# A change to a kernel

A Trainium2 kernel in Tile for eight cores. Each change is traced through the code before it is run; then its result is given, and at the end why.

## The inputs

From the reference program:

~~~python
D_MODEL = 1024
BATCH = 1
SEQ = 256
DEPTH = 2
GRID_W = 64
CTX_LEN = 256
NA_HEADS = 8
HEAD_DIM = 64
NA_WIDTH = NA_HEADS * HEAD_DIM
WIN_H_MAX = 8
WIN_W = 16
QBLK_W = 16
KBLK_W = QBLK_W + WIN_W
ROPE_THETA = 100.0
HY_WIDTH = 512
HY_ORDER = 2
HY_SHORT = 3
HY_BANDS = 16
HY_EMB = 1 + 2 * HY_BANDS
HY_FILTER_HIDDEN = 64
HY_SIN_FREQ = 1.0
HY_MAX_DECAY = math.log(1e-2) / 0.3
HY_MIN_DECAY = math.log(1e-2) / 1.5
N_BRANCH = 2
IN_COLS = 3 * NA_WIDTH + (HY_ORDER + 1) * HY_WIDTH + N_BRANCH * D_MODEL
N_GROUPS = 4
EXPERTS_PER_GROUP = 8
N_EXPERTS = N_GROUPS * EXPERTS_PER_GROUP
TOP_K = 2
D_EXPERT = 256
EPS = 1e-6
F32 = jnp.float32
kernel_name = 'hybrid_natten_hyena_hmoe_block'
_drawn_inputs = setup_float32
def setup_float32(seed: int = 0) -> dict:
    key = jax.random.key(0)
    ks = list(jax.random.split(key, 40))
    cnt = [0]
    def nrm(shape, scale):
        k = ks[cnt[0]]
        cnt[0] += 1
        return scale * jax.random.normal(k, shape, F32)
    D = D_MODEL
    G, E, F = N_GROUPS, EXPERTS_PER_GROUP, D_EXPERT
    return {
        'x': nrm((BATCH, SEQ, D), 1.0),
        'c': nrm((BATCH, D), 1.0),
        'ctx': nrm((BATCH, CTX_LEN, D), 1.0),
        'c_ctx': nrm((D,), 1.0),
        'ada_w': nrm((DEPTH, D, 6 * D), 0.5 * D ** -0.5),
        'ada_b': nrm((DEPTH, 6 * D), 0.02),
        'norm_mix': 1.0 + nrm((DEPTH, D), 0.05),
        'norm_ffn': 1.0 + nrm((DEPTH, D), 0.05),
        'w_in': nrm((DEPTH, D, IN_COLS), D ** -0.5),
        'q_norm': 1.0 + nrm((DEPTH, HEAD_DIM), 0.05),
        'k_norm': 1.0 + nrm((DEPTH, HEAD_DIM), 0.05),
        'rpb': nrm((DEPTH, NA_HEADS, 2 * WIN_H_MAX - 1, 2 * WIN_W - 1), 0.1),
        'short_w': nrm((DEPTH, HY_SHORT, (HY_ORDER + 1) * HY_WIDTH), 0.5),
        'short_b': nrm((DEPTH, (HY_ORDER + 1) * HY_WIDTH), 0.02),
        'flt_w1': nrm((DEPTH, HY_EMB, HY_FILTER_HIDDEN), HY_EMB ** -0.5),
        'flt_b1': nrm((DEPTH, HY_FILTER_HIDDEN), 0.1),
        'flt_w2': nrm((DEPTH, HY_FILTER_HIDDEN, HY_FILTER_HIDDEN), HY_FILTER_HIDDEN ** -0.5),
        'flt_b2': nrm((DEPTH, HY_FILTER_HIDDEN), 0.1),
        'flt_w3': nrm((DEPTH, HY_FILTER_HIDDEN, 2 * HY_ORDER * HY_WIDTH), HY_FILTER_HIDDEN ** -0.5),
        'hy_skip': nrm((DEPTH, HY_ORDER, HY_WIDTH), 1.0),
        'w_br_a': nrm((DEPTH, NA_WIDTH, D), NA_WIDTH ** -0.5),
        'w_br_b': nrm((DEPTH, HY_WIDTH, D), HY_WIDTH ** -0.5),
        'w_out': nrm((DEPTH, D, D), D ** -0.5),
        'w_group': nrm((DEPTH, D, G), D ** -0.5),
        'b_group': nrm((DEPTH, G), 0.01),
        'w_router': nrm((DEPTH, D, G * E), D ** -0.5),
        'b_router': nrm((DEPTH, G * E), 0.01),
        'moe_w1': nrm((DEPTH, G, E, D, F), D ** -0.5),
        'moe_w3': nrm((DEPTH, G, E, D, F), D ** -0.5),
        'moe_w2': nrm((DEPTH, G, E, F, D), F ** -0.5),
    }
def setup_float32(seed=0):
    import zlib
    import numpy as np
    out = dict(_drawn_inputs(seed))
    spreads = {}
    factors = {'q_norm': 8.0,
     'k_norm': 8.0,
     'rpb': 23.03,
     'short_b': 6.476,
     'flt_b1': 5.444,
     'flt_b2': 4.581,
     'b_group': 7.448,
     'b_router': 5.667}
    for name, (base, spread) in spreads.items():
        noise = np.random.default_rng([zlib.crc32(name.encode()), seed]).standard_normal(out[name].shape)
        drawn = base * np.exp(spread * noise) if base else spread * noise
        out[name] = jnp.asarray(drawn.astype(out[name].dtype))
    for name, factor in factors.items():
        out[name] = (out[name] * factor).astype(out[name].dtype)
    return out
def setup_inputs():
    return {k: jnp.asarray(v).astype(jnp.bfloat16) for k, v in setup_float32(0).items()}
~~~

## The kernel

This version passes the check below. Parts that the changes do not touch are left out, as marked.

~~~python
import math
import numpy as np
import ml_dtypes
import concourse.bass as bass
from concourse import mybir
from concourse.kernels.custom_comms.mesh import tile_mesh_allgather_device, tile_mesh_alltoall_device
BF = mybir.dt.bfloat16
HF = mybir.dt.float16
F32 = mybir.dt.float32
U32 = mybir.dt.uint32
ACT = mybir.ActivationFunctionType
ALU = mybir.AluOpType
AX = mybir.AxisListType
G = [list(range(8))]
EPS = 1e-6
CORES = ("core_a", "core_b", "hbm")
def input_shard_spec():
    return {
        "ada_w": (None, None, CORES),
        "ada_b": (None, CORES),
        "rpb": (None, CORES, None, None),
        "moe_w1": (None, None, CORES, None, None),
        "moe_w3": (None, None, CORES, None, None),
        "moe_w2": (None, None, CORES, None, None),
    }
def _consts():
    bf = ml_dtypes.bfloat16
    c = {}
    t = np.arange(256)
    w = 2 * np.pi * (t + 0.5) / 512.0
    ang = np.outer(t, w)
    C, S = np.cos(ang), np.sin(ang)
# ... lines 33 to 37 left out
    tt = pos / 255.0
    ww = 2 * np.pi * pos / 256.0
    f = np.linspace(1e-4, 15, 16)
    z = np.concatenate([tt[:, None], np.cos(f[None] * ww[:, None]), -np.sin(f[None] * ww[:, None])], -1)
    c["zT"] = np.ascontiguousarray(z.T).astype(np.float32)
    dmin, dmax = math.log(1e-2) / 1.5, math.log(1e-2) / 0.3
    deltas = np.abs(np.linspace(dmin, dmax, 512))
    dec = np.exp(-tt[:, None] * deltas[None])
# ... lines 46 to 62 left out
    m = np.tile(m[::-1], (2, 4))
# ... lines 64 to 77 left out
def kernel(tc, ins, outs):
    nc = tc.nc
    out = outs[0]
    V, A, PE, GP, SP = nc.vector, nc.scalar, nc.tensor, nc.gpsimd, nc.sync
    C = {k: nc.inline_tensor(v, name="c_" + k) for k, v in _consts().items()}
# ... lines 83 to 90 left out
    def ps(shape, dt=F32):
        return psp.tile(shape, dt, name="ps", tag="ps")
    def ct(shape, dt, name):
        return const.tile(shape, dt, name=name)
    def load_const(name, shape, dt, eng):
        t = ct(shape, dt, "k_" + name)
        eng.dma_start(out=t[:], in_=C[name][:])
        return t
    def gate(dst, src):
        GP.tensor_copy(dst, src)
    W = {}
    def warm(x, n):
        w = min(512, x.shape[1])
        p = ps([128, w])
        for _ in range(n):
            PE.matmul(p[:], x[:, 0:128], x[:, 0:w], start=True, stop=True)
    ENG = mybir.EngineType
# ... lines 108 to 110 left out
    def load_ada(l, after=None):
        t = wp.tile([128, 8, 768], BF, name="ada%d" % l, tag="wo")
        if after is not None:
            gate(t[0:1, 0, 0:1], after)
        for q in range(2):
            SP.dma_start(out=t[:, q * 4:(q + 1) * 4, :], in_=ins["ada_w"][l, q * 512:(q + 1) * 512, :].rearrange("(k p) c -> p k c", p=128))
        W["ada", l] = t
    def win_piece(l, g):
        src = ins["w_in"][l].rearrange("(k p) c -> p k c", p=128)
        t = W["win", l]
        if g < 6:
            SP.dma_start(out=t[:, :, g * 64:(g + 1) * 64], in_=src[:, :, bass.ds(pid * 64 + g * 512, 64)])
        else:
            g -= 6
            SP.dma_start(out=t[:, :, 384 + g * 128:512 + g * 128], in_=src[:, :, bass.ds(pid * 128 + 3072 + g * 1024, 128)])
    def alloc_win(l):
        W["win", l] = wp.tile([128, 8, 640], BF, name="win%d" % l, tag="win")
    def rsqrt_act(dst, mean):
        A.activation(dst, mean, ACT.Ln, bias=eps[:])
        A.activation(dst, dst, ACT.Exp, scale=-0.5)
    def ln_exp_tables():
        tc.keep_in_program_order(A.preload_act_table_set("natural_log_exp_and_others"))
    def rsqrt(dst, mean):
        V.tensor_scalar(dst, mean, EPS, None, ALU.add)
        GP.tensor_tensor(dst, dst, mhalf[:, 0:dst.shape[1]], ALU.pow)
    eps = ct([128, 1], F32, "eps")
    V.memset(eps[:], EPS)
    mhalf = ct([128, 4], F32, "mhalf")
    V.memset(mhalf[:], -0.5)
    rowsA = ct([32, 128], BF, "rowsA")
    rowsB = ct([64, 128], BF, "rowsB")
    V.memset(rowsB[:], 0.0)
    onesb = ct([128, 128], BF, "onesb")
    V.memset(onesb[:], 1.0)
    iota1h = ct([128, 64], HF, "iota1h")
    onesf = ct([128, 128], F32, "onesf")
    V.memset(onesf[:], 1.0)
    SP.dma_start(out=rowsA[0:8, :], in_=ins["c"][0].rearrange("(k p) -> k p", p=128))
    A.dma_start(out=rowsA[8:16, :], in_=ins["c_ctx"].rearrange("(k p) -> k p", p=128))
    identb = load_const("identb", [128, 128], BF, A)
    A.dma_start(out=rowsA[16:28, :], in_=ins["ada_b"].rearrange("l (j p) -> (l j) p", p=128))
    identh = load_const("identh", [128, 128], HF, A)
    xt = []
    for s, nm in enumerate(("x", "ctx")):
        t = big.tile([128, 2, 1024], BF, name="xt%d" % s, tag=("yp0", "cwb")[s])
        SP.dma_start(out=t[:], in_=ins[nm][0].rearrange("(i p) d -> p i d", p=128))
        xt.append(t)
    load_ada(0)
    zT = load_const("zT", [33, 256], F32, GP)
    fw1 = ct([33, 2, 64], BF, "fw1b")
    GP.dma_start(out=fw1[:], in_=ins["flt_w1"].rearrange("l k c -> k l c"))
    fb = ct([64, 2, 2], BF, "fb")
    for j in range(2):
        GP.dma_start(out=fb[:, j, :], in_=ins["flt_b%d" % (j + 1)].rearrange("l p -> p l"), allow_slow_non_contiguous=True)
    fw2 = ct([64, 2, 64], BF, "fw2b")
    GP.dma_start(out=fw2[:], in_=ins["flt_w2"].rearrange("l k c -> k l c"))
    GP.dma_start(out=rowsB[0:16, :], in_=ins["norm_mix"].rearrange("l (k p) -> (l k) p", p=128))
    GP.dma_start(out=rowsB[16:32, :], in_=ins["norm_ffn"].rearrange("l (k p) -> (l k) p", p=128))
    swr = ins["short_w"].rearrange("l k c -> (l k) c")
    for row, c0, off in ((32, 0, 0), (32, 64, 512), (38, 64, 1024)):
        SP.dma_start(out=rowsB[row:row + 6, c0:c0 + 64], in_=swr[:, bass.ds(pid * 64 + off, 64)])
    for row, c0, off in ((44, 0, 0), (44, 64, 512), (46, 64, 1024)):
        SP.dma_start(out=rowsB[row:row + 2, c0:c0 + 64], in_=ins["short_b"][:, bass.ds(pid * 64 + off, 64)])
    alloc_win(0)
    for g in range(3):
        win_piece(0, g)
    wr = ct([128, 2, 8, 40], BF, "wr")
    br = ct([1, 2, 40], BF, "br")
    V.memset(wr[:, :, :, 4:8], 0.0)
    V.memset(br[:, :, 4:8], -1e30)
    ss0 = ct([128, 4], F32, "ss0")
    xh = big.tile([128, 8, 2, 256], HF, name="xh", tag="ev")
    fw1f = ct([33, 2, 64], F32, "fw1f")
    fbf = ct([64, 2, 2], F32, "fbf")
    fw2f = ct([64, 2, 64], F32, "fw2f")
    FH = ct([64, 2, 256], F32, "FH")
    TB = ct([128, 48], F32, "TB")
    MA, MOD = {}, {}
    def x_square(n):
        sq = wk.tile([128, 1024], BF, name="sq0", tag="sq0", bufs=2)
        A.activation(sq[:], xt[n // 2][:, n % 2, :], ACT.Square, scale=1.0 / 32, accum_out=ss0[:, n:n + 1])
    def x_scale(n):
        xn = wk.tile([128, 1024], HF, name="xn0", tag="xn0", bufs=2)
        V.tensor_scalar(xn[:], xt[n // 2][:, n % 2, :], ss0[:, n:n + 1], None, ALU.mult)
        return xn
    def x_turn(n, xn):
        pt = ps([128, 8, 128], HF)
        for k in range(8):
            PE.transpose(pt[:, k, :], xn[:, k * 128:(k + 1) * 128], identh[:])
        (V.tensor_copy if n % 2 == 0 else A.copy)(xh[:, :, n // 2, (n % 2) * 128:(n % 2 + 1) * 128], pt[:])
    def mod_mm(l, k0, k1):
        p = ps([128, 6, 2])
        for j in range(6):
            for k in range(k0, k1):
                PE.matmul(p[:, j], W["ada", l][:, k, j * 128:(j + 1) * 128], csil[:, :, k], start=(k == k0), stop=(k == k1 - 1))
        return p
    def mod_bias(l):
        return TA[:, 16 + 6 * l:22 + 6 * l].unsqueeze(2).to_broadcast([128, 6, 2])
    def mod_tiles(l):
        MA[l] = ct([128, 8, 12], F32, "moda%d" % l)
        return ct([128, 6, 2], F32, "modc%d" % l), MA[l]
    def mod_finish(l):
        m = MA[l][:].rearrange("p r (j s) -> p (r j) s", s=2)
        r = {}
        for w, (ish, isc, nm) in enumerate(((0, 1, "1"), (3, 4, "2"))):
            a = ct([128, 8, 2], F32, "A%s%d" % (nm, l))
            V.scalar_tensor_tensor(a[:], m[:, isc * 8:isc * 8 + 8, :], 1.0,
                                   TB[:, w * 16 + l * 8:w * 16 + l * 8 + 8].unsqueeze(2).to_broadcast([128, 8, 2]), ALU.add, ALU.mult)
            r["A" + nm] = a[:]
            r["B" + nm] = m[:, ish * 8:ish * 8 + 8, :]
            if l == 0 and w == 0:
                yield r
        g1 = ct([128, 8, 2], F32, "G1h%d" % l)
        V.tensor_scalar(g1[:], m[:, 16:24, :], 0.5, None, ALU.mult)
        r["G1"] = g1[:]
        r["G2"] = m[:, 40:48, :]
        MOD[l] = r
        yield r
    MG = 12582912.0
    def filter_mm(j, rhs):
        p = ps([64, 2, 256])
        for l in range(2):
            PE.matmul(p[:, l], (fw1f, fw2f)[j][:, l, :], rhs(l), start=True, stop=True)
        x = wk.tile([64, 2, 256], F32, name="fx", tag="u1")
        for l in range(2):
            V.tensor_scalar(x[:, l], p[:, l], fbf[:, j, l:l + 1], None, ALU.add)
        return x
    def filter_red1(x, eng):
        km = big.tile([64, 2, 256], F32, name="fk", tag="nxa")
        eng.tensor_scalar(km[:], x[:], 1.0 / (2 * math.pi), MG, ALU.mult, ALU.add)
        return km
    def filter_red2(x, km, eng):
        eng.tensor_scalar(km[:], km[:], MG, -2 * math.pi, ALU.subtract, ALU.mult)
        eng.tensor_tensor(x[:], x[:], km[:], ALU.add)
        eng.tensor_scalar(x[:], x[:], 3.1415925, -3.1415925, ALU.min, ALU.max)
    e0 = ExitStack()
    mc0, ma0 = mod_tiles(0)
    cc0 = e0.enter_context(tc.collective(replica_groups=G, shared_outs=[ma0[:]], sems=1))
    pA = ps([128, 32], BF)
    PE.transpose(pA[:, 0:28], rowsA[0:28, :], identb[0:28, 0:28])
    TA = ct([128, 28], F32, "TA")
    V.tensor_copy(TA[:], pA[:, 0:28])
    x_square(0)
    th = ct([128, 16], F32, "cth")
    A.activation(th[:], TA[:, 0:16], ACT.Tanh, scale=0.5)
    V.tensor_scalar(th[:], th[:], 1.0, 0.5, ALU.add, ALU.mult)
    csil = ct([128, 2, 8], BF, "csil")
    V.tensor_tensor(csil[:].rearrange("p s k -> p (s k)"), th[:], TA[:, 0:16], ALU.mult)
    V.tensor_copy(fw1f[:], fw1[:])
    for n in range(1, 4):
        x_square(n)
    rsqrt(ss0[:, 0:2], ss0[:, 0:2])
    xn0, xn1 = x_scale(0), x_scale(1)
    V.tensor_copy(fbf[:], fb[:])
    fx = filter_mm(0, lambda l: zT[:])
    rsqrt(ss0[:, 2:4], ss0[:, 2:4])
    km = filter_red1(fx, GP)
    p = mod_mm(0, 0, 4)
    V.tensor_tensor(mc0[:], p[:], mod_bias(0), ALU.add)
    x_turn(0, xn0)
    xn2 = x_scale(2)
    p = mod_mm(0, 4, 8)
    V.tensor_tensor(mc0[:], p[:], mc0[:], ALU.add)
    inc = cc0.remote_dma_broadcast_einops(ma0[:], mc0[:].rearrange("p j s -> p (j s)"), remote_sem=cc0.sems[0], repeat="R p f -> S p R f")
    cc0.wait_inc(cc0.sems[0], inc, acquire=[ma0[:]])
    e0.close()
    fw3 = ct([64, 2, 4, 64], BF, "fw3b")
    gate(fw3[0:1, 0, 0, 0:1], mc0[0:1, 0, 0:1])
    filter_red2(fx, km, GP)
    x_turn(1, xn1)
    xn3 = x_scale(3)
    pB = ps([128, 64], BF)
    PE.transpose(pB[:, 0:48], rowsB[0:48, :], identb[0:48, 0:48])
    V.tensor_copy(TB[:], pB[:, 0:48])
    x_turn(2, xn2)
    x_turn(3, xn3)
    V.tensor_copy(fw2f[:], fw2[:])
    mf0 = mod_finish(0)
    m0 = next(mf0)
    h0 = big.tile([128, 8, 2, 256], HF, name="h0", tag="h0")
    for s in range(2):
        for k in range(8):
            a, b = m0["A1"][:, k, s:s + 1], m0["B1"][:, k, s:s + 1]
            if k in ((1, 4, 6), (2, 5))[s]:
                A.activation(h0[:, k, s, :], xh[:, k, s, :], ACT.Identity, scale=a, bias=b)
            else:
                V.tensor_scalar(h0[:, k, s, :], xh[:, k, s, :], a, b, ALU.mult, ALU.add)
    def qkv_mm(pq, pv, win, hl, s):
        for i in range(2):
            for k in range(8):
                PE.matmul(pq[:, s, i, :], hl(k, s, i), win[:, k, 0:128], start=(k == 0), stop=(k == 7))
            for k in range(8):
                PE.matmul(pv[:, s, i, :], hl(k, s, i), win[:, k, 128:192], start=(k == 0), stop=(k == 7))
    def hl0(k, s, i):
        return h0[:, k, s, i * 128:(i + 1) * 128]
    A.activation(FH[:], fx[:], ACT.Sin)
    pqv = ps([128, 2, 2, 128]), ps([128, 2, 2, 64])
    qkv_mm(*pqv, W["win", 0], hl0, 0)
    fx = filter_mm(1, lambda l: FH[:, l, :])
    filter_red2(fx, filter_red1(fx, V), V)
    A.activation(FH[:], fx[:], ACT.Sin)
    A.preload_act_table_set("natural_log_exp_and_others")
    qkv_mm(*pqv, W["win", 0], hl0, 1)
    pro.close()
    next(mf0)
    for l in range(2):
        SP.dma_start(out=fw3[:, l], in_=ins["flt_w3"][l].rearrange("k (a c) -> k a c", a=4)[:, :, bass.ds(pid * 64, 64)])
    decay = ct([128, 2, 2, 64], F32, "decay")
    SP.dma_start(out=decay[:], in_=C["decay"][:, :, :, bass.ds(pid * 64, 64)])
    dftf = load_const("dftf", [128, 2, 2, 256], BF, SP)
    for g in range(3, 6):
        win_piece(0, g)
    fpack = load_const("fpack", [128, 228], F32, SP)
    identf, iota4, iotae, iota1 = fpack[:, 0:128], fpack[:, 128:132], fpack[:, 132:164], fpack[:, 164:228]
    rope = load_const("rope", [128, 2, 2, 2, 64], F32, SP)
    gnb = ct([128, 2, 2, 64], BF, "gnb")
    SP.dma_start(out=gnb[:, :, 0, :], in_=ins["q_norm"][:, :].partition_broadcast(128))
    SP.dma_start(out=gnb[:, :, 1, :], in_=ins["k_norm"][:, :].partition_broadcast(128))
    gnf = ct([128, 2, 2, 64], F32, "gnf")
    V.tensor_scalar(gnf[:, :, 0, :], gnb[:, :, 0, :], 0.125, None, ALU.mult)
    V.tensor_copy(gnf[:, :, 1, :], gnb[:, :, 1, :])
    V.tensor_copy(iota1h[:], iota1)
    bpack = load_const("bpack", [128, 1792], BF, SP)
    tri = bpack[:, 1664:1792]
    dfti = bpack[:, 0:1024].rearrange("p (a i f) -> p a i f", a=2, i=2)
    flip = bpack[:, 1024:1152]
    mask = bpack[:, 1152:1664].rearrange("p (i c) -> p i c", i=2)
    skip = ct([128, 2, 2, 64], BF, "skip")
    SP.dma_start(out=skip[:].rearrange("p l o c -> p (l o) c"),
                 in_=ins["hy_skip"].rearrange("l o c -> (l o) c")[:, bass.ds(pid * 64, 64)].partition_broadcast(128))
    for g in range(6, 8):
        win_piece(0, g)
    def load_bias(l):
        bias = ct([128, 2, 256], BF, "bias%d" % l)
        rp = ins["rpb"]
        for qr in range(4):
            i, h = qr // 2, qr % 2
            base = rp[l, 0, 0, 0:1]
            src = bass.AP(base.tensor, base.offset + (7 - qr) * 31 + 15 - 63, [[1, 64], [31, 4], [1, 64]])
            SP.dma_start(out=bias[h * 64:(h + 1) * 64, i, :].rearrange("p (r c) -> p r c", r=4), in_=src)
        V.tensor_tensor(bias[:], bias[:], mask, ALU.min)
        W["bias", l] = bias
    load_bias(0)
    xo = big.tile([64, 1024], BF, name="xo", tag="yr1")
    SP.dma_start(out=xo[0:32, :], in_=ins["x"][0, bass.ds(pid * 32, 32), :])
    SP.dma_start(out=xo[32:64, :], in_=ins["ctx"][0, bass.ds(pid * 32, 32), :])
    def load_wab(l):
        wab = wp.tile([128, 8, 1024], BF, name="wab%d" % l, tag="wab")
        SP.dma_start(out=wab[0:64], in_=ins["w_br_a"][l].rearrange("(r p) d -> p r d", p=64))
        SP.dma_start(out=wab[64:128], in_=ins["w_br_b"][l].rearrange("(r p) d -> p r d", p=64))
        W["wab", l] = wab
    def load_wo(l, after=None):
        wo = wp.tile([128, 8, 1024], BF, name="wo%d" % l, tag="wo")
        for q in range(2):
            if after is not None and q == 0:
                gate(wo[0:1, 0, 0:1], after)
            SP.dma_start(out=wo[:, q * 4:(q + 1) * 4, :], in_=ins["w_out"][l, q * 512:(q + 1) * 512, :].rearrange("(k p) d -> p k d", p=128))
        W["wo", l] = wo
    def load_w13(l, e, after=None):
        for nm in ("w1", "w3"):
            w = wp.tile([128, 8, 256], BF, name="%s_%d_%d" % (nm, l, e), tag=nm, bufs=4)
            if after is not None and nm == "w1":
                gate(w[0:1, 0, 0:1], after)
            SP.dma_start(out=w[:], in_=ins["moe_" + nm][l, e, 0].rearrange("(k p) f -> p k f", p=128))
            W[nm, l, e] = w
    def load_w2(l, e, after=None):
        w2 = wp.tile([128, 2, 1024], BF, name="w2_%d_%d" % (l, e), tag="w2", bufs=4)
        if after is not None:
            gate(w2[0:1, 0, 0:1], after)
        SP.dma_start(out=w2[:], in_=ins["moe_w2"][l, e, 0].rearrange("(k p) d -> p k d", p=128))
        W["w2", l, e] = w2
# ... lines 382 to 390 left out
    FK = {}
    def filter_rest(l):
        w3 = ct([64, 256], F32, "fw3%d" % l)
        V.tensor_copy(w3[:], fw3[:, l].rearrange("p a c -> p (a c)"))
        h2 = FH[:, l]
        p3 = ps([128, 2, 2, 128])
        for i in range(2):
            PE.matmul(p3[:, i], h2[:, i * 128:(i + 1) * 128], w3[:], start=True, stop=True)
        hh = wk.tile([128, 2, 2, 2, 64], F32, name="fhh", tag="u1")
        for o in range(2):
            V.tensor_tensor(hh[:, :, :, o, :], p3[:].rearrange("p l d (o c) -> p l d o c", o=2)[:, :, :, o, :], decay[:], ALU.mult)
        ab = big.tile([128, 2, 2, 128], F32, name="fab", tag="nxa")
# ... lines 403 to 406 left out
        inv = big.tile([128, 128], F32, name="finv", tag="finv")
        V.tensor_scalar(inv[:], pn[:], EPS, None, ALU.add)
        V.reciprocal(inv[:], inv[:])
        SD = big.tile([128, 2, 2, 128], BF, name="fsd", tag="nsq")
        h4 = hh[:].rearrange("p l d o c -> p l d (o c)")
        GP.tensor_tensor(SD[:, 0], h4[:, :, 0], h4[:, :, 1], ALU.add)
        V.tensor_tensor(SD[:, 1], h4[:, :, 0], h4[:, :, 1], ALU.subtract)
        K = ct([128, 2, 2, 2, 64], F32, "K%d" % l)
        Kv = K[:].rearrange("p a j o c -> p a j (o c)")
# ... lines 416 to 420 left out
        V.tensor_tensor(K[:].rearrange("p a j o c -> p (a j) (o c)"), pk[:].rearrange("p a j c -> p (a j) c"),
                        inv[:].unsqueeze(1).to_broadcast([128, 4, 128]), ALU.mult)
        GP.tensor_tensor(Kv[:, 0], Kv[:, 0], skip[:, l].rearrange("p o c -> p (o c)").unsqueeze(1).to_broadcast([128, 2, 128]), ALU.add)
        FK[l] = K
    xres = big.tile([128, 8, 2, 32], F32, name="xres")
    ard = big.tile([128, 8, 2, 64], BF, name="ard")
    GP.memset(ard[:], 0.0)
    hev = None
    for l in range(2):
        last = l == 1
        ns = 1 if last else 2
        T = 32 * ns
        N = 8 * T
        win = W["win", l]
        if l == 0:
            hl = hl0
            def hr(k):
                return h0[:, k, :, :]
        else:
            hc = big.tile([128, 8, 2, 8, 32], HF, name="hc", tag="h0")
            for k in range(8):
                (V.tensor_copy if k % 2 == 0 else A.copy)(hc[:, k], hev[:, :, k].rearrange("p r s t -> p s r t"))
            def hl(k, s, i):
                return hc[:, k, s, 4 * i:4 * i + 4, :].rearrange("p r t -> p (r t)")
            def hr(k):
                return hev[:, :, k, 0, :]
        ah = big.tile([128, 8, ns, 32], BF, name="ah%d" % l, tag="ah")
        gs = big.tile([128, 8, 2, ns, 32], BF, name="gs%d" % l, tag="gs")
        gr = big.tile([128, 8, 2, ns * 32], BF, name="gr%d" % l, tag="gr")
        HV = {}
        def hyena_proj():
            scf = TB[:, 32:48]
            pu = ps([128, ns, 256])
            for k in range(8):
                PE.matmul(pu[:].rearrange("p s t -> p (s t)"), win[:, k, 192:320], hr(k), start=(k == 0), stop=(k == 7))
            pu2 = ps([128, ns, 256])
            for k in range(8):
                PE.matmul(pu2[64:128].rearrange("p s t -> p (s t)"), win[:, k, 320:384], hr(k), start=(k == 0), stop=(k == 7))
            u1 = big.tile([128, ns, 256], F32, name="u1_%d" % l, tag="u1")
            u1b = big.tile([64, ns, 256], BF, name="u1b_%d" % l, tag="u1b")
            u2 = big.tile([128, ns, 256], F32, name="u2_%d" % l, tag="u2")
            for (dst, src, sl, lo) in ((u1, pu, 0, 0), (u2, pu2, 1, 64)):
                tap = lambda i: TB[lo:, 32 + sl * 6 + l * 3 + i:33 + sl * 6 + l * 3 + i]
                A.activation(dst[lo:], src[lo:], ACT.Identity, scale=tap(1), bias=TB[lo:, 44 + sl * 2 + l:45 + sl * 2 + l])
                V.scalar_tensor_tensor(dst[lo:, :, 1:256], src[lo:, :, 0:255], tap(0), dst[lo:, :, 1:256], ALU.mult, ALU.add)
                V.scalar_tensor_tensor(dst[lo:, :, 0:255], src[lo:, :, 1:256], tap(2), dst[lo:, :, 0:255], ALU.mult, ALU.add)
                if sl == 0:
                    A.copy(u1b[:], u1[0:64])
            HV["u"] = (u1, u1b, u2)
        def hyena():
            u1, u1b, u2 = HV["u"]
            K = FK[l]
            z, zlo = u1b, 0
            for o in range(2):
# ... lines 475 to 478 left out
                zt = wk.tile([128, 2, ns, 64], BF, name="zt", tag="zt")
                A.copy(zt[:], pz[:])
                yield
                pf = ps([128, 2, 2, ns, 64])
# ... lines 483 to 488 left out
                prod = wk.tile([128, 2, 2, 2, ns, 64], BF, name="prod", tag="prod")
# ... lines 490 to 493 left out
                XW = wk.tile([128, 2, 2, ns, 64], BF, name="XW", tag="XW")
                V.tensor_tensor(XW[:, 0], prod[:, 0, :, 0], prod[:, 1, :, 1], ALU.subtract)
                V.tensor_tensor(XW[:, 1], prod[:, 1, :, 0], prod[:, 0, :, 1], ALU.add)
                yield
                pc = ps([128, ns, 256])
# ... lines 499 to 505 left out
                if o == 0:
                    z1 = wk.tile([128, ns, 256], BF, name="z1", tag="z1")
                    V.tensor_tensor(z1[64:128], pc[64:128], u1[64:128], ALU.mult)
                    z, zlo = z1, 64
                else:
                    for s in range(ns):
                        V.tensor_tensor(ah[64:128, :, s, :], pc[64:128, s, :].rearrange("p (a t) -> p a t", t=32),
                                        u2[64:128, s, :].rearrange("p (a t) -> p a t", t=32), ALU.mult)
                yield
        AT = {}
        def qkv():
            pq = ps([128, 2, 2, 128])
            pv = ps([128, 2, 2, 64])
            for s in range(2):
                qkv_mm(pq, pv, win, hl, s)
            AT["p"] = (pq, pv)
        def attn_norm():
            pq, pv = AT["p"]
            pf = pq[:].rearrange("p s i (a d) -> p (s i a) d", a=2)
            sq = wk.tile([128, 8, 64], F32, name="sqk", tag="sq0", bufs=2)
            A.activation(sq[:], pf, ACT.Square, scale=0.125)
            v = big.tile([128, 2, 2, 64], BF, name="v%d" % l, tag="v")
            A.copy(v[:], pv[:])
            ss = wk.tile([128, 8], F32, name="ssk", tag="ssk")
            V.tensor_reduce(ss[:], sq[:], AX.X, ALU.add)
            rs = wk.tile([128, 8], F32, name="rsk", tag="rsk")
            rsqrt_act(rs[:], ss[:])
            yield
            qn = wk.tile([128, 8, 64], F32, name="qn", tag="xn0", bufs=2)
# ... lines 535 to 537 left out
            q0 = wk.tile([128, 2, 2, 64], F32, name="q0", tag="q0")
            V.tensor_tensor(q0[:].rearrange("p i a d -> p i (a d)"), qnv[:, 0], gn, ALU.mult)
            q1 = wk.tile([128, 2, 2, 64], HF, name="q1", tag="q1")
            GP.tensor_tensor(q1[:].rearrange("p i a d -> p i (a d)"), qnv[:, 1], gn, ALU.mult)
            yield
            r1 = wk.tile([128, 2, 2, 64], F32, name="r1", tag="r1")
            r2 = wk.tile([128, 2, 2, 64], F32, name="r2", tag="r2")
            rot = wk.tile([128, 2, 2, 64], HF, name="rot", tag="rot")
            pl = wk.tile([128, 2, 64], HF, name="qpl", tag="qpl")
            A.copy(pl[:], q0[:, :, 0, :])
            GP.tensor_tensor(r1[:], q0[:], rope[:, 0], ALU.mult)
            h5 = lambda t: t.rearrange("p i a (h b j) -> p (i a h) b j", h=2, b=2)
            for b in range(2):
                V.tensor_tensor(h5(r2[:])[:, :, b, :], h5(q0[:])[:, :, 1 - b, :], h5(rope[:, 1])[:, :, b, :], ALU.mult)
            V.tensor_tensor(rot[:], r1[:], r2[:], ALU.add)
            yield
            pT = ps([64, 4, 128], HF)
# ... lines 555 to 558 left out
            t1 = wk.tile([64, 4, 128], HF, name="qkT1", tag="qkT1")
            A.copy(t1[:, 2 * last:4, :], pT[:, 2 * last:4, :])
            pT = ps([64, 6, 128], HF)
            for i in range(2):
# ... lines 563 to 566 left out
            t0 = wk.tile([64, 6, 128], HF, name="qkT0", tag="qkT0")
# ... lines 568 to 570 left out
        def attn_soft():
# ... lines 572 to 575 left out
            for s in range(ns):
                nk = 4 if s == 0 else 2
                Pm = wk.tile([128, 2, 128 * nk], HF, name="Pm%d" % s, tag=("sq0", "Pm1")[s], bufs=(2, 1)[s])
                for i in range(2):
                    S = ps([128, 128 * nk])
                    if s == 0:
                        PE.matmul(S[:, 0:256], flip, bias[:, i, :], start=True, stop=False)
                        PE.matmul(S[:, 0:256], t0[:, i, :], kx, start=False, stop=True)
                        PE.matmul(S[:, 256:512], t0[:, 4 + i, :], kc, start=True, stop=True)
                    else:
                        PE.matmul(S[:], t1[:, i, :], kc, start=True, stop=True)
                    mx = wk.tile([128, 1], F32, name="mx", tag="mx", bufs=4)
                    V.tensor_reduce(mx[:], S[:], AX.X, ALU.max, negate=True)
                    sm = wk.tile([128, 1], F32, name="sm", tag="sm", bufs=4)
                    A.activation(Pm[:, i, :], S[:], ACT.Exp, bias=mx[:], accum_out=sm[:])
# ... lines 591 to 598 left out
                PT = wk.tile([128, nk, 2, 128], HF, name="PT%d" % s, tag=("xn0", "PT1")[s], bufs=(2, 1)[s])
                V.tensor_copy(PT[:, 0:nk // 2], pT[:, 0:nk // 2])
                A.copy(PT[:, nk // 2:], pT[:, nk // 2:])
                yield
                po = ps([64, 256])
                for k in range(nk):
                    vt = v[:, k // 2, k % 2, :] if s == 0 else v[:, 1, k, :]
                    PE.matmul(po[:], vt, PT[:, k].rearrange("p i t -> p (i t)"), start=(k == 0), stop=(k == nk - 1))
                A.copy(ah[0:64, :, s, :], po[:].rearrange("p (a t) -> p a t", t=32))
                yield
        def gates(lead):
            for _ in range(lead):
                yield
            for g in range(2):
                p = ps([128, ns, 8, 32])
                for k in range(8):
                    if k == 4:
                        yield
                    PE.matmul(p[:].rearrange("p s a t -> p (s a t)"), win[:, k, 384 + g * 128:512 + g * 128], hr(k), start=(k == 0), stop=(k == 7))
                A.activation(gs[:, :, g], p[:].rearrange("p s a t -> p a s t"), ACT.Tanh, scale=0.5)
                yield
            tile_mesh_alltoall_device(tc, gr[:].rearrange("p r g t -> p r (g t)"), gs[:].rearrange("p r g s t -> p r (g s t)"), replica_groups=G)
        def weave(*gens):
            gens = list(gens)
            while gens:
                for g in list(gens):
                    try:
                        next(g)
                    except StopIteration:
                        gens.remove(g)
        def chain(*gens):
            for g in gens:
                yield from g()
        if l == 0:
# ... lines 633 to 635 left out
            weave(chain(attn_norm, attn_soft), hyena(), gates(4))
            pt = ps([128, 8, 64], BF)
            for k in range(8):
                PE.transpose(pt[:, k, :], xo[:, k * 128:(k + 1) * 128], identb[0:64, 0:64])
            V.tensor_copy(xres[:].rearrange("p k s t -> p k (s t)"), pt[:])
        else:
            hyena_proj()
            qkv()
            weave(hyena(), chain(attn_norm, attn_soft), gates(2))
        warm(W["wab", l][:].rearrange("p r d -> p (r d)"), 5)
        ar = big.tile([128, 8, T], BF, name="ar%d" % l, tag="ar")
# ... lines 647 to 652 left out
        V.tensor_copy(ard[0:64, :, 0, 0:T], ar[0:64])
        A.copy(ard[64:128, :, 1, 0:T], ar[64:128])
        ln_exp_tables()
        wab, wo = W["wab", l], W["wo", l]
        y = big.tile([128, 8, T], BF, name="y%d" % l, tag="y")
        for hf in range(2):
# ... lines 659 to 662 left out
            for d2 in range(2):
                dd = slice(hf * 4 + d2 * 2, hf * 4 + d2 * 2 + 2)
                yab = wk.tile([128, 2, 2, T], BF, name="yab", tag="yab", bufs=2)
                V.scalar_tensor_tensor(yab[:], gr[:, dd].rearrange("p r g t -> p r g t"), 1.0, pab[d2][:], ALU.add, ALU.mult)
                V.tensor_tensor(y[:, dd], yab[:, :, 0], yab[:, :, 1], ALU.add)
        po = ps([128, 8, T])
        for d in range(8):
# ... lines 670 to 673 left out
        else:
            xr = big.tile([128, 8, 1, 32], F32, name="xr1")
            GP.tensor_copy(xr[:], xres[:, :, 0:1, :])
        def bc(ap, k0=0, k1=8, st=ns):
            return ap[:, k0:k1, 0:st].rearrange("p k s -> p (k s)").unsqueeze(2).to_broadcast([128, (k1 - k0) * st, 32]) if st == 2 \
                else ap[:, k0:k1, 0:1].to_broadcast([128, k1 - k0, 32])
        def fl(ap):
            return ap.rearrange("p k s t -> p (k s) t")
        def resid(p, g, k0=0, k1=8):
            tmp = wk.tile([128, (k1 - k0) * ns, 32], F32, name="rtmp", tag="u1", bufs=1)
            V.tensor_tensor(tmp[:], p.rearrange("p k (s t) -> p (k s) t", t=32), bc(g, k0, k1), ALU.mult)
            V.tensor_tensor(fl(xr[:, k0:k1]), fl(xr[:, k0:k1]), tmp[:], ALU.add)
        def norm(a, b, dst, nst):
            sq = big.tile([128, 8, nst * 32], BF, name="nsq", tag="nsq")
# ... lines 688 to 691 left out
            xa = big.tile([128, 8 * nst, 32], F32, name="nxa", tag="nxa")
            V.tensor_tensor(xa[:], fl(xr[:]), bc(a, 0, 8, nst), ALU.mult)
            rs = wk.tile([128, nst * 32], F32, name="nms", tag="nms")
            rsqrt_act(rs[:], pn[:])
            V.tensor_tensor(xa[:].rearrange("p (k s) t -> p k (s t)", s=nst), xa[:].rearrange("p (k s) t -> p k (s t)", s=nst),
                            rs[:].unsqueeze(1).to_broadcast([128, 8, nst * 32]), ALU.mult)
            V.tensor_tensor(fl(dst[:]), xa[:], bc(b, 0, 8, nst), ALU.add)
        resid(po[:], MOD[l]["G1"])
        h2 = big.tile([128, 8, ns, 32], HF, name="h2_%d" % l, tag="h2")
        norm(MOD[l]["A2"], MOD[l]["B2"], h2, ns)
        J = T // 16
        pt = ps([T, 8, 128], HF)
        for k in range(8):
            PE.transpose(pt[:, k, :], h2[:, k].rearrange("p s t -> p (s t)"), identh[:])
        hto = wk.tile([T, 8, 128], HF, name="hto%d" % l, tag="sq0", bufs=2)
        V.tensor_copy(hto[:, 0:5], pt[:, 0:5])
        A.copy(hto[:, 5:8], pt[:, 5:8])
        htok = big.tile([128, J, 1024], HF, name="htok%d" % l, tag="ev")
        cwt = big.tile([128, J, 4], HF, name="cwt%d" % l, tag="cwt")
# ... lines 711 to 719 left out
        def rt(shape, dt, nm):
            return wk.tile(shape, dt, name="r_" + nm, tag="r_" + nm, bufs=1)
        m8, i8 = rt([T, 8], F32, "m8"), rt([T, 8], U32, "i8")
        V.max(m8[:], pl_[:, 0:8])
        V.max_index(i8[:], m8[:], pl_[:, 0:8])
        gi = rt([T, 1], F32, "gi")
# ... lines 726 to 729 left out
        V.tensor_tensor(el[:].rearrange("p (g e) -> p g e", g=4), pl_[:, 8:40].rearrange("p (g e) -> p g e", g=4),
                        pen[:].unsqueeze(2).to_broadcast([T, 4, 8]), ALU.subtract)
        v8, j8 = rt([T, 8], F32, "v8"), rt([T, 8], U32, "j8")
        V.max(v8[:], el[:])
        V.max_index(j8[:], v8[:], el[:])
        jf = rt([T, 2], F32, "jf")
# ... lines 736 to 749 left out
        V.tensor_scalar(c2[:], iotae[0:T], jf[:, 1:2], w12[:, 1:2], ALU.is_equal, ALU.mult)
        V.tensor_tensor(cw[:], c1[:], c2[:], ALU.add)
        inc.append(cc.remote_dma_broadcast_einops(cwt[:], cw[:].rearrange("t (s g) -> t s g", g=4), remote_sem=cc.sems[1],
                                                  rearrange="R (j p) S g -> S (R p) j g", sizes={"j": J}))
# ... lines 754 to 756 left out
        if l == 0:
            mc1, ma1 = mod_tiles(1)
            p = mod_mm(1, 0, 8)
            tc.keep_in_program_order(V.tensor_tensor(mc1[:], p[:], mod_bias(1), ALU.add))
            tile_mesh_allgather_device(tc, ma1[:], mc1[:].rearrange("p j s -> p (j s)"), "R p f -> S p R f", replica_groups=G)
        if l == 0:
            alloc_win(1)
            gate(W["win", 1][0:1, 0, 0:1], cwt[0:1, 0, 0:1])
            for g in range(8):
                win_piece(1, g)
            load_wab(1)
            load_bias(1)
        mt = big.tile([128, J, 4], BF, name="mt%d" % l, tag="mt")
# ... lines 770 to 777 left out
        cnt = rt([1, 1], mybir.dt.int32, "cnt")
        V.tensor_reduce(cnt[:], pp[0:1, J, :], AX.X, ALU.max)
        pos = rt([128, J, 4], HF, "pos%d" % l)
        V.scalar_tensor_tensor(pos[:], pp[:, 0:J], 1.0, mt[:], ALU.add, ALU.mult)
        warm(htok[:].rearrange("p j d -> p (j d)"), 3)
        O = big.tile([128, J, 4, 64], HF, name="onehot%d" % l, tag="onehot")
# ... lines 784 to 787 left out
        yps = [big.tile([128, 8, d1 - d0, T], BF, name="yp%d_%d" % (l, i), tag="yp%d" % i) for i, (d0, d1) in enumerate(grp)]
        mh = big.tile([128, 4096], BF, name="mh%d" % l, tag="h0")
        mo = big.tile([128, 2048], HF, name="mo%d" % l, tag="cwb")
        def y_out(d, p):
            (V.tensor_copy if d % 2 == 0 else A.copy)(yps[d // 3][:, :, d % 3, :], p)
        def silu_mul(dst, p1, p3, shape, extra=None):
            sa = wk.tile(shape, BF, name="sa", tag="XW")
            A.activation(sa[:], p1, ACT.Tanh, scale=0.5)
            sb = wk.tile(shape, BF, name="sb", tag="z1")
            V.scalar_tensor_tensor(sb[:], sa[:], 1.0, p1, ALU.add, ALU.mult)
            if extra is not None:
                V.tensor_tensor(sb[:], sb[:], extra, ALU.mult)
            V.tensor_tensor(dst, p3, sb[:] if len(dst.shape) == 2 else sb[:].rearrange("p (r t) -> p r t", t=dst.shape[2]), ALU.mult)
        rv = nc.values_load(cnt[0:1, 0:1], engines={ENG.PE, ENG.DVE, ENG.Activation}, min_val=0, max_val=512)
        with tc.If(rv > 64, preferred_fallthrough_block=False) as cmp:
# ... lines 803 to 806 left out
            for j in range(J):
                pt = ps([128, 8, 128], HF)
                for k in range(8):
                    PE.transpose(pt[:, k, :], htok[:, j, k * 128:(k + 1) * 128], identh[:])
                V.tensor_copy(evj, pt[:])
                V.tensor_copy(ctj, cwt[:, j].unsqueeze(2).to_broadcast([128, 4, 128]))
                pc = ps([128, 4, 128])
                for e in range(4):
                    PE.matmul(pc[:, e], ctj[:, e], identh[:], start=True, stop=True)
                A.copy(cwj, pc[:])
                for e in range(4):
                    for f in range(2):
# ... lines 819 to 824 left out
            for d in range(8):
                p = ps([128, 8, T])
                n = 0
                for e in range(4):
                    for f in range(2):
                        PE.matmul(p[:].rearrange("p r t -> p (r t)"), W["w2", l, e][:, f, d * 128:(d + 1) * 128],
                                  hid[:, e, f, :, 0:J, :] if J == 4 else hid[:, e, f, :, 0:J, :].rearrange("p r j t -> p r (j t)"),
                                  start=(n == 0), stop=(n == 7))
                        n += 1
# ... lines 834 to 836 left out
        with cmp.Else():
# ... lines 838 to 841 left out
            for d2 in range(4):
                pg = ps([128, 2, 256])
                for dd in range(2):
                    d = d2 * 2 + dd
                    for j in range(J):
                        PE.matmul(pg[:, dd], htok[:, j, d * 128:(d + 1) * 128], O[:, j].rearrange("p e s -> p (e s)"), start=(j == 0), stop=(j == J - 1))
                (V.tensor_copy if d2 % 2 == 0 else A.copy)(hs[:, d2 * 2:d2 * 2 + 2], pg[:])
            for q in range(2):
                p1, p3 = ps([128, 4, 64]), ps([128, 4, 64])
# ... lines 851 to 856 left out
            for q in range(2):
                pS = ps([128, J, 128], HF)
                for j in range(J):
                    PE.transpose(pS[:, j], O[:, j, 2 * q:2 * q + 2].rearrange("p e s -> p (e s)"), identh[:])
                (V.tensor_copy if q == 0 else A.copy)(sc[:, q].rearrange("c (r j p) -> c j r p", r=8, j=J), pS[:].rearrange("c j (r p) -> c j r p", r=8))
            pc = ps([128, 8])
            for q in range(2):
# ... lines 864 to 868 left out
            for q in range(2):
                for hf in range(2):
# ... lines 871 to 876 left out
                    if hf == 0:
                        V.tensor_scalar(dst, py[:], cws[:, q:q + 1], None, ALU.mult)
                    else:
                        A.activation(dst, py[:], ACT.Copy, scale=cws[:, q:q + 1])
            for d in range(8):
# ... lines 882 to 887 left out
        yrs = [big.tile([128, 8, d1 - d0, T], BF, name="yr%d_%d" % (l, i), tag="yr%d" % i) for i, (d0, d1) in enumerate(grp)]
        fp = lambda t: t[:].rearrange("p r d t -> p r (d t)")
        with tc.collective(replica_groups=G, shared_outs=[fp(t) for t in yrs], sems=3) as cc:
            inc = [cc.remote_dma_broadcast_einops(fp(yr), fp(yp), remote_sem=sem, rearrange="R P S F -> S P R F")
# ... lines 892 to 905 left out
        if not last:
            h1 = big.tile([128, 8, 2, 32], HF, name="h1n", tag="h2")
            norm(MOD[1]["A1"], MOD[1]["B1"], h1, 2)
            hev = big.tile([128, 8, 8, 2, 32], HF, name="hev", tag="ev")
# ... lines 910 to 914 left out
            for e in range(1, 4):
                load_w13(1, e, g1 if e == 1 else None)
            for e in range(4):
                load_w2(1, e)
        else:
            of = big.tile([32, 1024], BF, name="of", tag="yp1")
            for hf in range(2):
                p = ps([32, 4, 128])
                for d in range(4):
                    PE.transpose(p[:, d, :], xr[:, hf * 4 + d, 0, :], identf)
                (V.tensor_copy if hf == 0 else A.copy)(of[:, hf * 512:(hf + 1) * 512], p[:].rearrange("p d c -> p (d c)"))
            oa = wp.tile([32, 8, 1024], BF, name="oa", tag="wab")
            tile_mesh_allgather_device(tc, oa[:], of[:], "R p f -> S p R f", replica_groups=G)
# ... lines 928 to 930 left out
~~~

## The check

Each version is built for the chip and then run in the instruction-level simulator with its race detector on. The run must end, and the outputs must be finite and agree with the reference within bounds. A version can fail by a data race, a semaphore race, a deadlock, NaN or inf, wrong values, a read of memory that it has not written, or a refusal by the build. The simulator fills memory that was never written with NaN and refuses most reads of bytes that still belong to an earlier tile. Tile gives a tile its slot at its first write; tiles of one tag take their slots in the order in which the code first writes them, while other ready work may be reordered; a deadlock over slots is found when the kernel is built. The race detector takes semaphore waits and drains, with what follows from them, as order. Queue order serves between TensorE's matmuls and transposes, except in the row-tile case below; on another engine it does not order a compute instruction's write after an earlier compute instruction's read, whatever the distance. It also counts as data races, when nothing orders them, two engines on one PSUM bank and 32-partition quadrant, reads included; two matmuls from different row tiles of one tiling mode into one bank and quadrant; and two Pool instructions in which different Q7 cores both read or both write the same 16 partitions, the cores being counted from each operand's start partition. A wait on an engine's compute instruction covers its earlier compute instructions. Most reads of SBUF or PSUM bytes last written under another tensor's name are refused, padding included.

## Change 1, to the kernel above

~~~diff
--- before.py
+++ after.py
@@ -172,7 +172,7 @@
     for row, c0, off in ((44, 0, 0), (44, 64, 512), (46, 64, 1024)):
         SP.dma_start(out=rowsB[row:row + 2, c0:c0 + 64], in_=ins["short_b"][:, bass.ds(pid * 64 + off, 64)])
     alloc_win(0)
-    for g in range(3):
+    for g in range(2):
         win_piece(0, g)
     wr = ct([128, 2, 8, 40], BF, "wr")
     br = ct([1, 2, 40], BF, "br")
@@ -197,7 +197,7 @@
         pt = ps([128, 8, 128], HF)
         for k in range(8):
             PE.transpose(pt[:, k, :], xn[:, k * 128:(k + 1) * 128], identh[:])
-        (V.tensor_copy if n % 2 == 0 else A.copy)(xh[:, :, n // 2, (n % 2) * 128:(n % 2 + 1) * 128], pt[:])
+        (A.copy if n == 1 else V.tensor_copy)(xh[:, :, n // 2, (n % 2) * 128:(n % 2 + 1) * 128], pt[:])
     def mod_mm(l, k0, k1):
         p = ps([128, 6, 2])
         for j in range(6):
@@ -275,14 +275,17 @@
     cc0.wait_inc(cc0.sems[0], inc, acquire=[ma0[:]])
     e0.close()
     fw3 = ct([64, 2, 4, 64], BF, "fw3b")
-    gate(fw3[0:1, 0, 0, 0:1], mc0[0:1, 0, 0:1])
-    filter_red2(fx, km, GP)
+    gate(W["win", 0][0:1, 0, 128:129], mc0[0:1, 0, 0:1])
+    V.tensor_scalar(km[:], km[:], MG, -2 * math.pi, ALU.subtract, ALU.mult)
     x_turn(1, xn1)
     xn3 = x_scale(3)
     pB = ps([128, 64], BF)
     PE.transpose(pB[:, 0:48], rowsB[0:48, :], identb[0:48, 0:48])
     V.tensor_copy(TB[:], pB[:, 0:48])
+    V.tensor_tensor(fx[:], fx[:], km[:], ALU.add)
     x_turn(2, xn2)
+    V.tensor_scalar(fx[:], fx[:], 3.1415925, -3.1415925, ALU.min, ALU.max)
+    A.activation(FH[:], fx[:], ACT.Sin)
     x_turn(3, xn3)
     V.tensor_copy(fw2f[:], fw2[:])
     mf0 = mod_finish(0)
@@ -299,20 +302,21 @@
         for i in range(2):
             for k in range(8):
                 PE.matmul(pq[:, s, i, :], hl(k, s, i), win[:, k, 0:128], start=(k == 0), stop=(k == 7))
+        for i in range(2):
             for k in range(8):
                 PE.matmul(pv[:, s, i, :], hl(k, s, i), win[:, k, 128:192], start=(k == 0), stop=(k == 7))
     def hl0(k, s, i):
         return h0[:, k, s, i * 128:(i + 1) * 128]
-    A.activation(FH[:], fx[:], ACT.Sin)
     pqv = ps([128, 2, 2, 128]), ps([128, 2, 2, 64])
+    fx = filter_mm(1, lambda l: FH[:, l, :])
     qkv_mm(*pqv, W["win", 0], hl0, 0)
-    fx = filter_mm(1, lambda l: FH[:, l, :])
     filter_red2(fx, filter_red1(fx, V), V)
     A.activation(FH[:], fx[:], ACT.Sin)
     A.preload_act_table_set("natural_log_exp_and_others")
     qkv_mm(*pqv, W["win", 0], hl0, 1)
     pro.close()
     next(mf0)
+    win_piece(0, 2)
     for l in range(2):
         SP.dma_start(out=fw3[:, l], in_=ins["flt_w3"][l].rearrange("k (a c) -> k a c", a=4)[:, :, bass.ds(pid * 64, 64)])
     decay = ct([128, 2, 2, 64], F32, "decay")
~~~

### Trace

1. The diff, hunk by hunk.
 - Hunk 1: the early loop `for g in range(3)` becomes `range(2)`, so `win_piece(0, 2)` leaves that place. Buffer: `W["win", 0]`, [128, 8, 640] BF, tag `win`.
 - Hunk 2: `x_turn` evacuates with `A.copy` only for n = 1; n = 3 moves to VectorE. PSUM tile `pt`, destination `xh`.
 - Hunk 3: the `fw3` gate becomes a gate on `W["win", 0][0:1, 0, 128:129]`. `filter_red2(fx, km, GP)` is opened into three VectorE lines, spread between the turns. The first `Sin` moves up.
 - Hunk 4: `qkv_mm` gets a separate i loop for `pv`; `filter_mm(1, ...)` goes ahead of the s = 0 call; `win_piece(0, 2)` is added after `next(mf0)`.

2. Hunk 1, columns. For g < 6, `win_piece` writes `t[:, :, g * 64:(g + 1) * 64]`: g = 0 gives 0:64, g = 1 gives 64:128, g = 2 gives 128:192. After the early loop only columns 0:128 have a writer. The later loops are `range(3, 6)` and `range(6, 8)`, covering 192:384 and 384:640. Columns 128:192 depend on the moved call alone.

3. Hunk 2. Does n = 3 on VectorE leave some part of `xh` unwritten? The destination `xh[:, :, n // 2, (n % 2) * 128:...]` gives (0, 0:128), (0, 128:256), (1, 0:128), (1, 128:256) for n = 0 to 3. All four are still written. Both engines may read PSUM and write HF to SBUF. This closes.

4. Hunk 3, the filter. Do the opened lines compute the same thing? `filter_red2` performs subtract and multiply on `km`, add into `x`, then min and max. The new lines do these in that order with the same constants, and `Sin` on `fx` follows the clamp. `km` was written by `filter_red1(fx, GP)`, and Tile tracks GpSimd to VectorE. The arithmetic is unchanged.

5. Hunk 3, `fw3`. Does losing its gate leave bytes unwritten? The gate wrote one element; the DMA loop over l writes `fw3[:, l]`, [64, 4, 64] for each of two l, the whole tile. `filter_rest` reads it later. It was a delay only.

6. Hunk 4, PSUM. Could the split i loop break accumulation? For `pq`, groups i = 0 and i = 1 run one after the other, each from `start=(k == 0)` to `stop=(k == 7)`; `pv` likewise, in its own tile. The Trainium skill's PSUM page says a first matmul clears bits, not data, over the bank, so finished groups keep their values. No two groups are open in one bank.

7. Hunk 4, `filter_mm(1, ...)`. Are its operands ready? `FH` is written by the moved `Sin`; `fw2f` is copied after `x_turn(3, xn3)`, ahead of this call; `fbf` was copied earlier. The new `fx` (tag `u1`) is written after `FH` has been traced from the old one. `pqv` now gets its first write after that PSUM tile, in the order the code writes it. Nothing is cyclic here.

8. Hunk 4, the moved load. Which comes first in the traced program, the reads of 128:192 or the DMA? The reader is `PE.matmul(pv[:, s, i, :], hl(k, s, i), win[:, k, 128:192], ...)`. First trip: s = 0, i = 0, k = 0 reads `win[:, 0, 128:192]`, 128 partitions by 64 columns. A middle trip, s = 0, i = 1, k = 4, reads `win[:, 4, 128:192]`; the last, s = 1, i = 1, k = 7, reads `win[:, 7, 128:192]`. Both `qkv_mm(*pqv, W["win", 0], hl0, 0)` and `(..., 1)` stand above `pro.close()`, `next(mf0)` and `win_piece(0, 2)`. Tile derives its dependencies from accesses in traced order, so the DMA becomes a write after these reads: it must wait for the matmuls, never the reverse.

9. Does the gate supply the bytes? `gate(W["win", 0][0:1, 0, 128:129], mc0[0:1, 0, 0:1])` writes one element: partition 0, k = 0, column 128. The first `pv` matmul needs 128 × 64 elements, so 8191 have no writer. Could an earlier tile have left data there? `alloc_win(0)` is the first tile of tag `win` in the printed code; the pool set-up is left out, but either case fails: never-written bytes, or another tile's bytes.

10. Weighing. The unwritten read in step 8 is certain on every schedule, at the s = 0 `pv` matmuls. The other edits close. If the read is not stopped itself, the NaN fill passes through `pv` into `v` and the outputs, which would appear as NaN instead. The forecast is a failure on the read of `win[:, k, 128:192]` before its load.

Verdict before the run: it reads memory that it has not written, or goes out of bounds (chance of passing: 2 in 100).

### Result

The version read memory that it had not written, or went out of bounds.

~~~text
concourse.bass_interp.WorkerFailure: Worker process crashed during simulation: 1 (exit code 1), 2 (exit code 1), 3 (exit code 1), 4 (exit code 1), 5 (exit code 1), 6 (exit code 1), 7 (exit code 1), 8 (exit code 1)
Worker 1 raised RuntimeError: Attempt to read data for sbuf tensor win0_158 (id: 22) accessed memory that's partially uninitialized
(The other workers' errors are in this exception's `raised`, and on stderr.)
~~~

## Trying a fix

Steps 8 and 9 found this fault. The message's `win0_158` is the tile `W["win", 0]`, and "partially uninitialized" fits columns 128:192, where only the gate's one element is written before `qkv_mm` reads them. The repair puts `win_piece(0, 2)` directly behind that gate, so the delayed load still precedes both readers.

~~~diff
--- before.py
+++ after.py
@@ -277,4 +277,5 @@
     fw3 = ct([64, 2, 4, 64], BF, "fw3b")
     gate(W["win", 0][0:1, 0, 128:129], mc0[0:1, 0, 0:1])
+    win_piece(0, 2)
     V.tensor_scalar(km[:], km[:], MG, -2 * math.pi, ALU.subtract, ALU.mult)
     x_turn(1, xn1)
@@ -317,5 +318,4 @@
     pro.close()
     next(mf0)
-    win_piece(0, 2)
     for l in range(2):
         SP.dma_start(out=fw3[:, l], in_=ins["flt_w3"][l].rearrange("k (a c) -> k a c", a=4)[:, :, bass.ds(pid * 64, 64)])
~~~

The DMA covers all of columns 128:192 and is ordered after the gate's write, and the `pv` matmuls are ordered after the DMA. The gate needs only `mc0`, which depends on nothing from `win`, so no cycle arises. No tile or byte is added. The remaining risk is a second fault hidden so far, in the moved `Sin` or in the PSUM slot order, including under left-out pool lines; steps 4 and 7 argue against one. Chance of passing: 92 in 100.

The patched version passed the check.

The run confirms that with `win_piece(0, 2)` directly behind the gate the version passes; the patched version was not run on a chip. The patch cures the fault: the `pv` matmuls now wait for the load. It keeps the gate and the delay behind `mc0`, and gives up only the later place of the load, below both `qkv_mm` calls. The passing run did not test the other hunks one by one.

## Why change 1 failed

The deciding rule comes from Tile's behaviour: dependencies follow the order in which the code writes the accesses, so a load written below its readers becomes a write after them and cannot supply them. Before the change the early loop `for g in range(3)` stood above both `qkv_mm` calls and so protected these reads. A chip would be harmed too, since by the code all `pv` products of layer 0, in both `qkv_mm` calls on `pqv`, would multiply whatever bytes SBUF held (not run).

The trace in hindsight. The forecast was right. Steps 8 and 9 decided it and hold. The result settles step 9's open alternative: the simulator reported uninitialized bytes, not an earlier tile's. The pool set-up that step 9 mentions is left out, but the finding did not rest on it. The patched version's pass also agrees with the closings of steps 3 to 7, whose edits it keeps.

To carry over. When a change moves a load, or one piece of a load loop, find the first read of the bytes that it brings and check that the load, or another write of all those bytes, is written above that read; a one-element gate write does not stand in for the load.
